# Tensor engine's feed-forward up-projection: device loop over the four column passes replaced by build-time unrolling

A Trainium2 kernel in raw Bass, reviewed for correctness before it was run.

## The reference

~~~python
import math
import jax
import jax.numpy as jnp
from jax import lax
import numpy as np
D_MODEL = 2048
BATCH = 1
SEQ = 256
DEPTH = 2
HEAD_DIM = 128
N_SLOTS = D_MODEL // HEAD_DIM
N_EVEN = (DEPTH + 1) // 2
N_ODD = DEPTH // 2
NSA_HEADS = 8
NSA_GROUPS = 2
NSA_HPG = NSA_HEADS // NSA_GROUPS
CMP_BLOCK = 32
CMP_STRIDE = 16
CMP_HIDDEN = 256
SEL_BLOCK = 64
SEL_TOP_N = 16
WINDOW = 512
MLA_HEADS = 8
MLA_Q_RANK = 512
MLA_KV_RANK = 256
MLA_NOPE = 128
MLA_ROPE = 64
MLA_V = 128
DSA_HEADS = 16
DSA_KV_HEADS = 4
IDX_HEADS = 16
IDX_DIM = 64
IDX_ROPE = 32
DSA_TOPK_MAX = 256
REL_BUCKETS = 32
REL_MAX_DIST = 128
FFN_HIDDEN = 4096
CONV_WIDTH = 3
ROPE_THETA = 10000.0
EPS = 1e-6
Q_BLOCK = 128
NEG = -1e30
FORCE = 1e9
EVEN_COLS = NSA_HEADS * HEAD_DIM + 6 * NSA_GROUPS * HEAD_DIM + 3 * NSA_HEADS + MLA_Q_RANK + MLA_KV_RANK + MLA_ROPE
EVEN_OUT = NSA_HEADS * HEAD_DIM + MLA_HEADS * MLA_V
ODD_COLS = DSA_HEADS * HEAD_DIM + 2 * DSA_KV_HEADS * HEAD_DIM + IDX_HEADS * IDX_DIM + IDX_DIM + IDX_HEADS
ODD_OUT = DSA_HEADS * HEAD_DIM
kernel_name = "hybrid_nsa_mla_dsa_convffn"
def _offsets(sizes):
    return [int(v) for v in np.cumsum(sizes)[:-1]]
def rms_norm(x, g):
    xf = x.astype(jnp.float32)
    y = xf * lax.rsqrt(jnp.mean(xf * xf, axis=-1, keepdims=True) + EPS)
    return (y * g.astype(jnp.float32)).astype(x.dtype)
def masked_softmax(logits, mask):
    lf = jnp.where(mask, logits.astype(jnp.float32), NEG)
    p = jax.nn.softmax(lf, axis=-1)
    return p * jnp.any(mask, axis=-1, keepdims=True)
def t5_bucket(dist):
    n = jnp.maximum(dist, 0)
    max_exact = REL_BUCKETS // 2
    nf = jnp.maximum(n, 1).astype(jnp.float32)
    large = max_exact + (jnp.log(nf / max_exact) / math.log(REL_MAX_DIST / max_exact)
                         * (REL_BUCKETS - max_exact)).astype(jnp.int32)
    large = jnp.minimum(large, REL_BUCKETS - 1)
    return jnp.where(n < max_exact, n, large)
def rope_tables(seq_len, dim):
    half = dim // 2
    inv = ROPE_THETA ** (-jnp.arange(half, dtype=jnp.float32) / half)
    ang = jnp.arange(seq_len, dtype=jnp.float32)[:, None] * inv[None, :]
    return jnp.cos(ang), jnp.sin(ang)
def apply_rope(x, cos, sin):
    half = x.shape[-1] // 2
    x1 = x[..., :half].astype(jnp.float32)
    x2 = x[..., half:].astype(jnp.float32)
    return jnp.concatenate([x1 * cos - x2 * sin, x1 * sin + x2 * cos], axis=-1).astype(x.dtype)
def ada_modulate(c, w, b):
    m = jax.nn.silu(c) @ w + b
    shift, scale, gate = jnp.split(m, 3, axis=-1)
    return shift[:, None], scale[:, None], gate[:, None]
def compress(x, pe, w1, b1, w2, b2):
    B_, S_, G_, d = x.shape
    ch = x.reshape(B_, S_ // CMP_STRIDE, CMP_STRIDE, G_, d)
    blk = jnp.concatenate([ch[:, :-1], ch[:, 1:]], axis=2) + pe[None, None, :, None, :]
    nc = blk.shape[1]
    flat = jnp.moveaxis(blk, 3, 2).reshape(B_, nc, G_, CMP_BLOCK * d)
    return jax.nn.gelu(flat @ w1 + b1) @ w2 + b2
def nsa_attention(q, k_cmp, v_cmp, k_slc, v_slc, k_win, v_win, gates, tbl):
    B_, S_, H_, d = q.shape
    G_, hpg = NSA_GROUPS, NSA_HPG
    nc = k_cmp.shape[1]
    ns = S_ // SEL_BLOCK
    n_sel = min(SEL_TOP_N, ns)
    nk_sel = n_sel * SEL_BLOCK
    scale = d ** -0.5
    cmp_start = jnp.arange(nc) * CMP_STRIDE
    cmp_end = cmp_start + CMP_BLOCK - 1
    blk_ids = jnp.arange(ns)
    sel_start = blk_ids * SEL_BLOCK
    overlap = jnp.clip(jnp.minimum(cmp_start[:, None] + CMP_BLOCK, sel_start[None, :] + SEL_BLOCK)
                       - jnp.maximum(cmp_start[:, None], sel_start[None, :]), 0, None
                       ).astype(jnp.float32) / CMP_BLOCK
    ks_blocks = k_slc.reshape(B_, ns, SEL_BLOCK, G_, d).transpose(0, 3, 1, 2, 4)
    vs_blocks = v_slc.reshape(B_, ns, SEL_BLOCK, G_, d).transpose(0, 3, 1, 2, 4)
    kw_pad = jnp.pad(k_win, ((0, 0), (WINDOW, 0), (0, 0), (0, 0)))
    vw_pad = jnp.pad(v_win, ((0, 0), (WINDOW, 0), (0, 0), (0, 0)))
    tbl_heads = tbl.reshape(REL_BUCKETS, G_, hpg)
    tbl_g = tbl_heads.transpose(1, 0, 2)
    b_ix = jnp.arange(B_)[:, None, None, None]
    g_ix = jnp.arange(G_)[None, :, None, None]
    off_blk = jnp.arange(SEL_BLOCK)
    off_win = jnp.arange(Q_BLOCK + WINDOW)
    def block(bi):
        q0 = bi * Q_BLOCK
        t = q0 + jnp.arange(Q_BLOCK)
        qb = lax.dynamic_slice_in_dim(q, q0, Q_BLOCK, axis=1).reshape(B_, Q_BLOCK, G_, hpg, d)
        gb = jax.nn.sigmoid(lax.dynamic_slice_in_dim(gates, q0, Q_BLOCK, axis=1).astype(jnp.float32)
                            ).reshape(B_, Q_BLOCK, G_, hpg, 3)
        dist_c = t[:, None] - cmp_end[None, :]
        bias_c = tbl_heads[t5_bucket(dist_c)].transpose(2, 3, 0, 1)
        s_c = jnp.einsum('bqghd,bkgd->bghqk', qb, k_cmp) * scale + bias_c
        p_c = masked_softmax(s_c, dist_c >= 0)
        o_c = jnp.einsum('bghqk,bkgd->bqghd', p_c.astype(v_cmp.dtype), v_cmp)
        imp = jnp.einsum('bghqk,kn->bgqn', p_c, overlap)
        tb = t // SEL_BLOCK
        forced = (blk_ids[None, :] == 0) | (blk_ids[None, :] == tb[:, None]) | (blk_ids[None, :] == tb[:, None] - 1)
        causal_blk = sel_start[None, :] <= t[:, None]
        score = jnp.where(forced, FORCE, jnp.where(causal_blk, imp, NEG))
        _, idx = lax.top_k(score, n_sel)
        k_g = ks_blocks[b_ix, g_ix, idx].reshape(B_, G_, Q_BLOCK, nk_sel, d)
        v_g = vs_blocks[b_ix, g_ix, idx].reshape(B_, G_, Q_BLOCK, nk_sel, d)
        pos_s = (idx[..., None] * SEL_BLOCK + off_blk).reshape(B_, G_, Q_BLOCK, nk_sel)
        dist_s = t[None, None, :, None] - pos_s
        bias_s = jnp.moveaxis(tbl_g[g_ix, t5_bucket(dist_s)], -1, 2)
        s_s = jnp.einsum('bqghd,bgqkd->bghqk', qb, k_g) * scale + bias_s
        p_s = masked_softmax(s_s, (dist_s >= 0)[:, :, None])
        o_s = jnp.einsum('bghqk,bgqkd->bqghd', p_s.astype(v_g.dtype), v_g)
        kw = lax.dynamic_slice_in_dim(kw_pad, q0, Q_BLOCK + WINDOW, axis=1)
        vw = lax.dynamic_slice_in_dim(vw_pad, q0, Q_BLOCK + WINDOW, axis=1)
        pos_w = q0 - WINDOW + off_win
        dist_w = t[:, None] - pos_w[None, :]
        mask_w = (pos_w[None, :] >= 0) & (dist_w >= 0) & (dist_w < WINDOW)
        bias_w = tbl_heads[t5_bucket(dist_w)].transpose(2, 3, 0, 1)
        s_w = jnp.einsum('bqghd,bkgd->bghqk', qb, kw) * scale + bias_w
        p_w = masked_softmax(s_w, mask_w)
        o_w = jnp.einsum('bghqk,bkgd->bqghd', p_w.astype(vw.dtype), vw)
        o = gb[..., 0:1] * o_c + gb[..., 1:2] * o_s + gb[..., 2:3] * o_w
        return o.reshape(B_, Q_BLOCK, H_ * d).astype(q.dtype)
    out = lax.map(block, jnp.arange(S_ // Q_BLOCK))
    return out.transpose(1, 0, 2, 3).reshape(B_, S_, H_ * d)
def mla_attention(q_nope, q_pe, k_nope, k_pe, v):
    B_, S_, H_, _ = q_nope.shape
    dv = v.shape[-1]
    scale = (MLA_NOPE + MLA_ROPE) ** -0.5
    kpos = jnp.arange(S_)
    def block(bi):
        q0 = bi * Q_BLOCK
        t = q0 + jnp.arange(Q_BLOCK)
        qn = lax.dynamic_slice_in_dim(q_nope, q0, Q_BLOCK, axis=1)
        qr = lax.dynamic_slice_in_dim(q_pe, q0, Q_BLOCK, axis=1)
        s = (jnp.einsum('bqhd,bkhd->bhqk', qn, k_nope) + jnp.einsum('bqhd,bkd->bhqk', qr, k_pe)) * scale
        p = masked_softmax(s, kpos[None, :] <= t[:, None])
        o = jnp.einsum('bhqk,bkhd->bqhd', p.astype(v.dtype), v)
        return o.reshape(B_, Q_BLOCK, H_ * dv)
    out = lax.map(block, jnp.arange(S_ // Q_BLOCK))
    return out.transpose(1, 0, 2, 3).reshape(B_, S_, H_ * dv)
def dsa_attention(q, k, v, iq, ik, iw, tbl):
    B_, S_, H_, d = q.shape
    kvh = k.shape[2]
    hpg = H_ // kvh
    k_sel = min(DSA_TOPK_MAX, S_ // 4)
    scale = d ** -0.5
    kpos = jnp.arange(S_)
    b_ix = jnp.arange(B_)[:, None, None]
    def block(bi):
        q0 = bi * Q_BLOCK
        t = q0 + jnp.arange(Q_BLOCK)
        iqb = lax.dynamic_slice_in_dim(iq, q0, Q_BLOCK, axis=1)
        iwb = lax.dynamic_slice_in_dim(iw, q0, Q_BLOCK, axis=1).astype(jnp.float32)
        rel = jax.nn.relu(jnp.einsum('bqhd,bkd->bqhk', iqb, ik).astype(jnp.float32))
        score = jnp.einsum('bqhk,bqh->bqk', rel, iwb)
        score = jnp.where(kpos[None, None, :] <= t[None, :, None], score, NEG)
        _, idx = lax.top_k(score, k_sel)
        kg = k[b_ix, idx]
        vg = v[b_ix, idx]
        dist = t[None, :, None] - idx
        bias = tbl[t5_bucket(dist)].reshape(B_, Q_BLOCK, k_sel, kvh, hpg).transpose(0, 3, 4, 1, 2)
        qb = lax.dynamic_slice_in_dim(q, q0, Q_BLOCK, axis=1).reshape(B_, Q_BLOCK, kvh, hpg, d)
        s = jnp.einsum('bqghd,bqkgd->bghqk', qb, kg) * scale + bias
        p = masked_softmax(s, (dist >= 0)[:, None, None])
        o = jnp.einsum('bghqk,bqkgd->bqghd', p.astype(vg.dtype), vg)
        return o.reshape(B_, Q_BLOCK, H_ * d)
    out = lax.map(block, jnp.arange(S_ // Q_BLOCK))
    return out.transpose(1, 0, 2, 3).reshape(B_, S_, H_ * d)
def even_mixer(h, rel_bias, w_in, w_out, nsa_qk_g, cmp_pe, cmp_w1, cmp_b1, cmp_w2, cmp_b2,
               mla_q_norm_g, mla_kv_norm_g, mla_w_uq, mla_w_ukv, mla_nope_g, mla_rope_g):
    B_, S_, _ = h.shape
    proj = h @ w_in
    sizes = (NSA_HEADS * HEAD_DIM, 6 * NSA_GROUPS * HEAD_DIM, 3 * NSA_HEADS, MLA_Q_RANK, MLA_KV_RANK, MLA_ROPE)
    q_n, kv_n, gate_n, cq, ckv, kpe = jnp.split(proj, _offsets(sizes), axis=-1)
    q_n = rms_norm(q_n.reshape(B_, S_, NSA_HEADS, HEAD_DIM), nsa_qk_g[0])
    kv_n = kv_n.reshape(B_, S_, 6, NSA_GROUPS, HEAD_DIM)
    k_cmp = rms_norm(compress(kv_n[:, :, 0], cmp_pe[0], cmp_w1[0], cmp_b1[0], cmp_w2[0], cmp_b2[0]), nsa_qk_g[1])
    v_cmp = compress(kv_n[:, :, 1], cmp_pe[1], cmp_w1[1], cmp_b1[1], cmp_w2[1], cmp_b2[1])
    k_slc = rms_norm(kv_n[:, :, 2], nsa_qk_g[1])
    k_win = rms_norm(kv_n[:, :, 4], nsa_qk_g[1])
    gates = gate_n.reshape(B_, S_, NSA_HEADS, 3)
    o_nsa = nsa_attention(q_n, k_cmp, v_cmp, k_slc, kv_n[:, :, 3], k_win, kv_n[:, :, 5], gates,
                          rel_bias[:, :NSA_HEADS])
    qf = (rms_norm(cq, mla_q_norm_g) @ mla_w_uq).reshape(B_, S_, MLA_HEADS, MLA_NOPE + MLA_ROPE)
    kvf = (rms_norm(ckv, mla_kv_norm_g) @ mla_w_ukv).reshape(B_, S_, MLA_HEADS, MLA_NOPE + MLA_V)
    cos, sin = rope_tables(S_, MLA_ROPE)
    q_nope = rms_norm(qf[..., :MLA_NOPE], mla_nope_g[0])
    q_pe = apply_rope(rms_norm(qf[..., MLA_NOPE:], mla_rope_g[0]), cos[:, None], sin[:, None])
    k_nope = rms_norm(kvf[..., :MLA_NOPE], mla_nope_g[1])
    k_pe = apply_rope(rms_norm(kpe, mla_rope_g[1]), cos, sin)
    o_mla = mla_attention(q_nope, q_pe, k_nope, k_pe, kvf[..., MLA_NOPE:])
    return jnp.concatenate([o_nsa, o_mla], axis=-1) @ w_out
def odd_mixer(h, rel_bias, w_in, w_out, qk_g):
    B_, S_, _ = h.shape
    proj = h @ w_in
    sizes = (DSA_HEADS * HEAD_DIM, DSA_KV_HEADS * HEAD_DIM, DSA_KV_HEADS * HEAD_DIM, IDX_HEADS * IDX_DIM, IDX_DIM, IDX_HEADS)
    q, k, v, iq, ik, iw = jnp.split(proj, _offsets(sizes), axis=-1)
    q = rms_norm(q.reshape(B_, S_, DSA_HEADS, HEAD_DIM), qk_g[0])
    k = rms_norm(k.reshape(B_, S_, DSA_KV_HEADS, HEAD_DIM), qk_g[1])
    v = v.reshape(B_, S_, DSA_KV_HEADS, HEAD_DIM)
    cos, sin = rope_tables(S_, IDX_ROPE)
    iq = iq.reshape(B_, S_, IDX_HEADS, IDX_DIM)
    iq = jnp.concatenate([apply_rope(iq[..., :IDX_ROPE], cos[:, None], sin[:, None]), iq[..., IDX_ROPE:]], axis=-1) * (IDX_DIM ** -0.5)
    ik = jnp.concatenate([apply_rope(ik[..., :IDX_ROPE], cos, sin), ik[..., IDX_ROPE:]], axis=-1)
    iw = iw * (IDX_HEADS ** -0.5)
    return dsa_attention(q, k, v, iq, ik, iw, rel_bias) @ w_out
def conv_ffn(h, w_up, conv_w, conv_b, w_down):
    S_ = h.shape[1]
    u = h @ w_up
    up = jnp.pad(u, ((0, 0), (CONV_WIDTH - 1, 0), (0, 0)))
    u = sum(conv_w[j] * up[:, j:j + S_] for j in range(CONV_WIDTH)) + conv_b
    gate, val = jnp.split(u, 2, axis=-1)
    return (jax.nn.silu(gate) * val) @ w_down
def setup_inputs(seed: int = 0) -> dict:
    key = jax.random.key(seed)
    ks = jax.random.split(key, 32)
    def w(k, shape, fan_in, mult=1.0):
        return jax.random.normal(k, shape, jnp.float32) * (mult * fan_in ** -0.5)
    def gain(k, shape):
        return 1.0 + 0.05 * jax.random.normal(k, shape, jnp.float32)
    def bias(k, shape, s=0.02):
        return s * jax.random.normal(k, shape, jnp.float32)
    D = D_MODEL
    return {
        "x": jax.random.normal(ks[0], (BATCH, SEQ, D), jnp.float32),
        "c": jax.random.normal(ks[1], (BATCH, D), jnp.float32),
        "rel_bias": bias(ks[2], (REL_BUCKETS, N_SLOTS), 0.5),
        "ada_w": w(ks[3], (DEPTH, 2, D, 3 * D), D, 0.5),
        "ada_b": bias(ks[4], (DEPTH, 2, 3 * D)),
        "norm_g": gain(ks[5], (DEPTH, 2, D)),
        "ev_w_in": w(ks[6], (N_EVEN, D, EVEN_COLS), D),
        "ev_w_out": w(ks[7], (N_EVEN, EVEN_OUT, D), EVEN_OUT),
        "nsa_qk_g": gain(ks[8], (N_EVEN, 2, HEAD_DIM)),
        "cmp_pe": bias(ks[9], (N_EVEN, 2, CMP_BLOCK, HEAD_DIM), 0.1),
        "cmp_w1": w(ks[10], (N_EVEN, 2, CMP_BLOCK * HEAD_DIM, CMP_HIDDEN), CMP_BLOCK * HEAD_DIM),
        "cmp_b1": bias(ks[11], (N_EVEN, 2, CMP_HIDDEN)),
        "cmp_w2": w(ks[12], (N_EVEN, 2, CMP_HIDDEN, HEAD_DIM), CMP_HIDDEN),
        "cmp_b2": bias(ks[13], (N_EVEN, 2, HEAD_DIM)),
        "mla_q_norm_g": gain(ks[14], (N_EVEN, MLA_Q_RANK)),
        "mla_kv_norm_g": gain(ks[15], (N_EVEN, MLA_KV_RANK)),
        "mla_w_uq": w(ks[16], (N_EVEN, MLA_Q_RANK, MLA_HEADS * (MLA_NOPE + MLA_ROPE)), MLA_Q_RANK),
        "mla_w_ukv": w(ks[17], (N_EVEN, MLA_KV_RANK, MLA_HEADS * (MLA_NOPE + MLA_V)), MLA_KV_RANK),
        "mla_nope_g": gain(ks[18], (N_EVEN, 2, MLA_NOPE)),
        "mla_rope_g": gain(ks[19], (N_EVEN, 2, MLA_ROPE)),
        "od_w_in": w(ks[20], (N_ODD, D, ODD_COLS), D),
        "od_w_out": w(ks[21], (N_ODD, ODD_OUT, D), ODD_OUT),
        "dsa_qk_g": gain(ks[22], (N_ODD, 2, HEAD_DIM)),
        "ffn_w_up": w(ks[23], (DEPTH, D, 2 * FFN_HIDDEN), D),
        "ffn_conv_w": w(ks[24], (DEPTH, CONV_WIDTH, 2 * FFN_HIDDEN), CONV_WIDTH),
        "ffn_conv_b": bias(ks[25], (DEPTH, 2 * FFN_HIDDEN)),
        "ffn_w_down": w(ks[26], (DEPTH, FFN_HIDDEN, D), FFN_HIDDEN),
    }
def reference(x, c, rel_bias, ada_w, ada_b, norm_g, ev_w_in, ev_w_out, nsa_qk_g, cmp_pe, cmp_w1, cmp_b1,
              cmp_w2, cmp_b2, mla_q_norm_g, mla_kv_norm_g, mla_w_uq, mla_w_ukv, mla_nope_g, mla_rope_g,
              od_w_in, od_w_out, dsa_qk_g, ffn_w_up, ffn_conv_w, ffn_conv_b, ffn_w_down):
    for i in range(DEPTH):
        j = i // 2
        shift, scale, gate = ada_modulate(c, ada_w[i, 0], ada_b[i, 0])
        h = rms_norm(x, norm_g[i, 0]) * (1.0 + scale) + shift
        if i % 2 == 0:
            mix = even_mixer(h, rel_bias, ev_w_in[j], ev_w_out[j], nsa_qk_g[j], cmp_pe[j], cmp_w1[j],
                             cmp_b1[j], cmp_w2[j], cmp_b2[j], mla_q_norm_g[j], mla_kv_norm_g[j],
                             mla_w_uq[j], mla_w_ukv[j], mla_nope_g[j], mla_rope_g[j])
        else:
            mix = odd_mixer(h, rel_bias, od_w_in[j], od_w_out[j], dsa_qk_g[j])
        x = x + gate * mix
        shift, scale, gate = ada_modulate(c, ada_w[i, 1], ada_b[i, 1])
        h = rms_norm(x, norm_g[i, 1]) * (1.0 + scale) + shift
        x = x + gate * conv_ffn(h, ffn_w_up[i], ffn_conv_w[i], ffn_conv_b[i], ffn_w_down[i])
    return x
_drawn_inputs = setup_inputs
def setup_inputs(seed=0):
    import zlib
    import numpy as np
    out = dict(_drawn_inputs(seed))
    spreads = {}
    factors = {'nsa_qk_g': 8.0,
     'cmp_pe': 6.564,
     'cmp_b1': 8.0,
     'cmp_b2': 8.0,
     'mla_q_norm_g': 8.0,
     'mla_kv_norm_g': 8.0,
     'mla_nope_g': 8.0,
     'mla_rope_g': 8.0,
     'dsa_qk_g': 8.0,
     'ffn_conv_b': 5.931,
     'rel_bias': 3.278}
    for name, (base, spread) in spreads.items():
        noise = np.random.default_rng([zlib.crc32(name.encode()), seed]).standard_normal(out[name].shape)
        drawn = base * np.exp(spread * noise) if base else spread * noise
        out[name] = jnp.asarray(drawn.astype(out[name].dtype))
    for name, factor in factors.items():
        out[name] = (out[name] * factor).astype(out[name].dtype)
    return out
~~~

## The kernel before

This version passed the check below.

Parts that the change does not touch are left out, as marked.

~~~python
import math
from contextlib import ExitStack, contextmanager
import numpy as np
import concourse.bass as bass
from concourse import mybir
F32 = mybir.dt.float32
F32R = mybir.dt.float32r
ALU = mybir.AluOpType
ACT = mybir.ActivationFunctionType
AX_X = mybir.AxisListType.X
P = 128
D = 2048
S = 256
ST = S // P
KT = D // P
HD = 128
NSA_H, NSA_G, MLA_H, DSA_H, DSA_KV = 8, 2, 8, 16, 4
Q_RANK, KV_RANK, ROPE = 512, 256, 64
IDX_H, IDX_D, IDX_ROPE = 16, 64, 32
BANK_TURNS = (0, 2, 1, 3)
BIAS_BANKS = (4, 5, 6, 7, 2, 0, 1, 3)
TOPK = min(256, S // 4)
CMP_BLOCK, CMP_STRIDE, CMP_HID = 32, 16, 256
NCMP = S // CMP_STRIDE - 1
FFN = 4096
FT = FFN // P
BUCKETS, SLOTS, MAX_DIST = 32, 16, 128
EPS, NEG = 1e-6, -1e30
TAKEN = -3e38
E_Q, E_KV, E_GATE = 0, NSA_H * HD, NSA_H * HD + 6 * NSA_G * HD
E_CQ = E_GATE + 3 * NSA_H
E_CKV, E_KPE = E_CQ + Q_RANK, E_CQ + Q_RANK + KV_RANK
E_COLS = E_KPE + ROPE
O_K = DSA_H * HD
O_V = O_K + DSA_KV * HD
O_IQ = O_V + DSA_KV * HD
O_IK = O_IQ + IDX_H * IDX_D
O_IW = O_IK + IDX_D
O_COLS = O_IW + IDX_H
NB = 512
UK = 1
LATENT = E_COLS - E_GATE
EV_BLOCKS = ((E_KV, NB), (E_KV + NB, NB), (E_KV + 2 * NB, NB), (E_GATE, LATENT // 2), (E_GATE + LATENT // 2, LATENT // 2), (0, NB), (NB, NB))
EV_ADA = (6, 11, 16, 20, 24, 28, 32, 43, 47, 51, 55, 61, 67, 71, 75, 79, 83, 87, 98, 102, 105, 108)
OD_BLOCKS = ((O_IQ, NB), (O_IQ + NB, 296), (O_IQ + NB + 296, 296), (O_K, NB), (0, NB), (NB, NB), (2 * NB, NB), (3 * NB, NB), (O_V, NB))
OD_NORMED = (3, 4, 5, 6, 7)
EARLY_GATE = 8
OD_ADA = (6, 10, 14, 18, 22, 31, 40, 48, 52, 61, 64, 67, 74, 86, 110, 114, 119, 124, 130, 135)
RING = 8
UNIT = UK * NB
ROWS = {}
# ... lines 52 to 56 left out
ROWS_A = _at
PE_COL = P
CW_COL = 2 * P
CB_COL = CW_COL + 2 * 3 * 2 * FT
PRM = CB_COL + 2 * 2 * FT
C_ID, C_CAUSAL = 0, P
C_CMASK = C_CAUSAL + S
C_VALID = C_CMASK + ST * NCMP
# ... lines 65 to 68 left out
C_COLS = C_SIN32 + ST * IDX_ROPE // 2
FWD0 = S - 1
FWD = 2 * S
def constants():
# ... lines 73 to 97 left out
    fold = np.tile(np.eye(32, dtype=np.float32), (4, 1))
# ... lines 99 to 102 left out
class Lane:
# ... lines 104 to 109 left out
    def after(self):
        if self.last is not None:
            self.eng.wait_ge(self.last[0].handle, self.last[1])
    @contextmanager
    def loop(self, start, end, per, tail):
        base = {s: s.n for s in per}
        assert base[tail] > 0
        self.after()
        with self.eng.Fori(start, end) as i:
            for s, k in per.items():
                s.n = base[s] + (i - start) * k
# ... lines 121 to 125 left out
NATIVE = "ev_mid"
AHEAD = 6
# ... lines 128 to 144 left out
def trunk_program(nc, x, c, rel_bias, ada_w, ada_b, norm_g, ev_w_in, ev_w_out, nsa_qk_g, cmp_pe, cmp_w1, cmp_b1,
# ... lines 146 to 148 left out
    PLAN, SKIPPED = weight_plan()
    MIX, MIX_LATE = even_middle()
# ... lines 151 to 155 left out
    PAIRS_BEFORE = {(0, "in"): 0, (1, "in"): 8, (1, "out"): 16, (2, "in"): 32, (3, "in"): 40, (3, "out"): 48}
    GATE_SUMS = (0, 2, 3, 5, 6)
    ctx = ExitStack()
    with ctx:
        def sb(name, shape, dt=F32):
            return ctx.enter_context(nc.sbuf_tensor(name, shape, dt))
        def sem(name):
            return ctx.enter_context(nc.semaphore(name))
# ... lines 164 to 166 left out
        with nc.sbuf_tensor("hT", [P, KT, S], F32) as hT:
# ... lines 168 to 173 left out
        with nc.sbuf_tensor("ring", [P, RING, UNIT], F32) as ring:
# ... lines 175 to 192 left out
        NORMED = ST * O_COLS
        SPLIT = NORMED + ST * D
        def layout(*tensors):
            with ExitStack() as region:
                return [region.enter_context(nc.sbuf_tensor(*t)) for t in tensors]
# ... lines 198 to 215 left out
        ps = ctx.enter_context(nc.psum_tensor("ps", [P, 8, 512], F32))
# ... lines 217 to 222 left out
        KVF = MLA_H * 2 * HD
        QF = MLA_H * (HD + ROPE)
# ... lines 225 to 265 left out
        acc_bias = sem("acc_bias")
        unit_used = sig("unit_used")
        dve_s = sig("dve_s")
        ada_used = sig("ada_used")
# ... lines 270 to 296 left out
        def wsrc(w, k0, kn, c0, n):
            return w[k0 * P:(k0 + kn) * P, c0:c0 + n] if isinstance(c0, int) else w[k0 * P:(k0 + kn) * P, bass.ds(c0, n)]
        n_params = [0]
        STAGE_IN = ("ev_in", "up0", "od_in", "up1")
        FIRST_MOD, DIRECT = 2 * KT, 4
        MOD_PASSES = (0, 4, 0, 4)
        ONE, TWO = [(0, 1, 0), (1, 1, 0)], [(0, 2, 0), (1, 2, 0), (0, 2, 1), (1, 2, 1)]
        GATE4 = [(2, 4, k) for k in range(4)]
        MOD_PASS = ([], GATE4 + TWO, [], GATE4)
        MOD_REST = ([(2, k) for k in range(KT)] + [(t, k) for k in range(KT) for t in (0, 1)],
                    [(t, k) for k in range(8, KT) for t in (0, 1)],
                    [(2, k) for k in range(KT)] + [(t, k) for k in range(KT) for t in (0, 1)], [])
        GATE_UNITS = (KT, 4 * 8, KT, KT)
# ... lines 310 to 321 left out
        CLEARED = (2, 5, 8, 11, 12)
        EV_MEANS = ((0, 8), (8, 14), (16, 24), (24, 32))
# ... lines 324 to 327 left out
        CMP_REST = 0
        def unit_in_step(n_sub, m):
            return m % 2 == 1 or m in (8, 16, 24) if n_sub == 0 else m % 4 != 3
        EV_UNITS = []
        for h in range(NSA_H):
            EV_UNITS += [("slc", h), ("win", h), ("cmp", h), ("mla", h)]
        OD_UNITS = [("dsa", h) for h in range(DSA_H)]
# ... lines 335 to 342 left out
        class Att:
            def __init__(self, tag, units):
# ... lines 345 to 354 left out
                self.o_hi, self.o_lo = sig(f"{tag}_o_hi"), sig(f"{tag}_o_lo")
                self.last_of = [n for n in range(len(units)) if n + 1 == len(units) or self.qh[n + 1] != self.qh[n]]
                self.first_of = [0] + [n + 1 for n in self.last_of[:-1]]
                self.kt = [h + (NSA_H if kind == "mla" else 0) for kind, h in (units[n] for n in self.first_of)]
        EVA, ODA = Att("ev", EV_UNITS), Att("od", OD_UNITS)
        LAG = 3
        S_B, T_B, O_B, Q_B = 4, 5, 6, 7
# ... lines 362 to 384 left out
        SPLIT_AT, PRODUCT_AT = 4, 6
# ... lines 386 to 393 left out
        def _(sp):
# ... lines 395 to 421 left out
            def unit(idx, u, src, dst):
                if not (isinstance(idx, int) and idx < RING):
                    sp.wait_ge(unit_used.handle, idx - (RING - 1))
                sp.dma_start(dst, src).then_inc(landed[u % RING], 16)
            def matrix(first, w, units, c0, n, idx_extra=0):
# ... lines 427 to 444 left out
            def narrow(name, w, units):
                with sp.Fori(0, 2) as i:
                    for b in range(2):
                        matrix(PLAN[name] + units * b, w, units, i * (2 * NB) + b * NB, NB, i * (2 * units))
# ... lines 449 to 455 left out
            def up(name, w):
                with sp.Fori(0, 4) as i:
                    for s in range(2):
                        for gv in range(2):
# ... lines 460 to 474 left out
        def _(pool):
# ... lines 476 to 484 left out
            def load(m, n, t, k, extra=0):
                slot, landed_, _ = mod_slot(m)
                slots = 4 if m < FIRST_MOD else 2
                if not (isinstance(extra, int) and m < slots):
                    pool.wait_ge(ada_used.handle, extra + (m - slots + 1) - (DIRECT if m >= FIRST_MOD else 0))
                l = n if t == 2 else n + 1
                w = ada_w[l // 2, l % 2]
                src = w[k * P:(k + 1) * P, t * D:(t + 1) * D] if isinstance(k, int) else w[bass.ds(k * P, P), t * D:(t + 1) * D]
                pool.dma_start(slot, src).then_inc(landed_, 16)
            for m in range(4):
# ... lines 495 to 499 left out
            for n in range(4):
# ... lines 501 to 508 left out
                if MOD_PASSES[n] > 0:
                    with pool.Fori(0, MOD_PASSES[n]) as i:
                        for j, (t, step, k) in enumerate(MOD_PASS[n]):
                            load(first_mod(n) + j, n, t, i * step + k, i * per)
# ... lines 513 to 538 left out
        def pe_attention(pe, lane, att, product, in_front):
            units, qh = att.units, att.qh
            def queries(n):
                if n >= len(units) or n not in att.first_of:
                    return
                q = qh[n]
# ... lines 545 to 560 left out
            def rotary(n):
                if n >= len(units) or units[n][0] != "mla":
                    return
                h = units[n][1]
# ... lines 565 to 615 left out
            def values(n):
# ... lines 617 to 628 left out
                else:
# ... lines 630 to 633 left out
                    late = ps[:, O_B, P:S]
                    if first and not last:
                        nc.tensor.matmul(o, v(0), PT[:, n % 2, 0:S], start=True, stop=False)
                        ins = nc.tensor.matmul(late, v(1), PT[:, n % 2, 2 * P:3 * P], start=False, stop=False)
# ... lines 638 to 662 left out
        def _(pe):
# ... lines 664 to 732 left out
                        for t in range(ST):
                            ins = nc.tensor.transpose(ps[:, turn_bank(n, b), k * S + t * P:k * S + (t + 1) * P],
                                                      xn[:, t, (2 * b + k) * P:(2 * b + k + 1) * P], ident)
                    lane.done(ins, xT)
            def parts_of(hi, lo):
                return tuple((lambda k, t, x=x: x[:, k, t * P:(t + 1) * P]) for x in (hi, lo))
            def parts_of_heads(att):
                return (lambda k, t: head_hi(att, att.kt.index(k), t)), (lambda k, t: hT_lo[:, k, t * P:(t + 1) * P])
            h_parts, act_parts = parts_of(hT_hi, hT_lo), parts_of(act_hi, act_lo)
            def rows_block(name, first, units, n, bank, left, extra=0, pairs_before=None, part=None):
                for u in range(*(part or (0, units))):
                    g = PLAN[name] + first + u
                    if pairs_before is not None:
                        pe.wait_ge(h_lo.handle, pairs_before + u // 2 + 1)
                    w_hi, w_lo = (r[:, g % RING, 0:UK * n].rearrange("p (k n) -> p k n", k=UK)
                                  for r in (ring_hi, ring_lo))
                    for k in range(UK):
                        start, stop = u == 0 and k == 0, u == units - 1 and k == UK - 1
                        pe.wait_ge(hi_ok.handle, extra * UK + nth(name, first + u, k))
                        for t in range(ST):
                            o = ps[:, bank + t, 0:n]
                            hi, lo = (x(u * UK + k, t) for x in left)
                            nc.tensor.matmul(o, hi, w_hi[:, k, :], start=start, stop=False)
                            nc.tensor.matmul(o, lo, w_hi[:, k, :], start=False, stop=False)
                        pe.wait_ge(lo_ok.handle, extra * UK + nth(name, first + u, k))
                        for t in range(ST):
                            ins = nc.tensor.matmul(ps[:, bank + t, 0:n], left[0](u * UK + k, t), w_lo[:, k, :], start=False, stop=stop)
                    lane.done(ins, unit_used)
            def gate_rows(n, js=range(4)):
                pe.wait_ge(ada_used.handle, first_used(n) + GATE_UNITS[n])
                for j in js:
                    ins = nc.tensor.matmul(ps[:, (6 + j % 2) if n % 2 == 0 else 4 + j, :], ones[:, :], acc[:, 2, j * NB:(j + 1) * NB],
                                           start=True, stop=True)
                lane.done(ins, gate_red)
            def warm(products, bank):
                for _ in range(products):
                    nc.tensor.matmul(ps[:, bank, :], ones[:, :], con[:, 0:NB], start=True, stop=True)
            def keep_warm(n):
                bank = 3 if n % 2 == 0 else 1
                pe.wait_ge(res_out.handle, 4 * n + (2 if n % 2 == 0 else 3))
                warm(6, bank)
            def head_product(name, att, left):
                def product(q, b):
                    kt, at, start, stop = att.kt[q], 2 * q + b, q == 0, q == KT - 1
                    w_hi, w_lo = (x[:, (PLAN[name] + at) % RING, :] for x in (ring_hi, ring_lo))
                    pe.wait_ge(hi_ok.handle, nth(name, at, 0))
                    for t in range(ST):
                        hi, lo = (x(kt, t) for x in left)
                        nc.tensor.matmul(ps[:, 2 * b + t, :], hi, w_hi, start=start, stop=False)
                        nc.tensor.matmul(ps[:, 2 * b + t, :], lo, w_hi, start=False, stop=False)
                    pe.wait_ge(lo_ok.handle, nth(name, at, 0))
                    for t in range(ST):
                        ins = nc.tensor.matmul(ps[:, 2 * b + t, :], left[0](kt, t), w_lo, start=False, stop=stop)
                    lane.done(ins, unit_used)
                return product
            def turn_compressed():
                for g in range(NSA_G):
                    ins = nc.tensor.transpose(ps[:, 6, g * NCMP:(g + 1) * NCMP], kc[:, g * HD:(g + 1) * HD], con[0:NCMP, C_ID:C_ID + NCMP])
                lane.done(ins, kc_T)
                pe.wait_ge(kcT_ok.handle, 1)
            def heads_out(name, n, att):
                left = parts_of_heads(att)
                pe_attention(pe, lane, att, head_product(name, att, left), {2: turn_compressed} if n == 0 else {})
                gate_rows(n, range(0, 2))
                rows_block(name, 2 * KT, KT, NB, 4, left, part=(0, 6))
                pe.wait_ge(gate_ok.handle, 4 * n + 2)
                gate_rows(n, range(2, 4))
                rows_block(name, 2 * KT, KT, NB, 4, left, part=(6, KT))
                pe.wait_ge(gate_ok.handle, 4 * n + 4)
                pe.wait_ge(res_out.handle, 4 * n + 1)
                rows_block(name, 3 * KT, KT, NB, 0, left, part=(0, 7))
                column_sums(n + 1)
                rows_block(name, 3 * KT, KT, NB, 0, left, part=(7, 12))
                column_turn(n + 1)
                rows_block(name, 3 * KT, KT, NB, 0, left, part=(12, KT))
                keep_warm(n)
            def down(name, n):
                rows_block(name, 0, FT, NB, 0, act_parts, pairs_before=PAIRS_BEFORE[n, "out"])
                pe.wait_ge(up_pair.handle, 32 * (n // 2 + 1))
                gate_rows(n)
                rows_block(name, FT, FT, NB, 2, act_parts)
                for b in range(2):
                    pe.wait_ge(res_out.handle, 4 * n + 1 + b)
                    if b == 0 or n == 3:
                        rows_block(name, FT * (2 + b), FT, NB, 2 * b, act_parts)
                    else:
                        pe.wait_ge(gate_ok.handle, 4 * (n + 1))
                        column_sums(n + 1)
                        rows_block(name, FT * (2 + b), FT, NB, 2 * b, act_parts, part=(0, 6))
                        column_turn(n + 1)
                        rows_block(name, FT * (2 + b), FT, NB, 2 * b, act_parts, part=(6, FT))
                        keep_warm(n)
            def up(name, f):
                def one_pass(i):
                    for s in range(2):
                        if f > 0 or not isinstance(i, int):
                            pe.wait_ge(up_pair.handle, i * 8 + (32 * f + 4 * s - 4))
                        for gv in range(2):
                            for u in range(KT):
                                at = 2 * KT * s + KT * gv + u
                                g = PLAN[name] + at
                                if isinstance(i, int) and at in (2, 4):
                                    normed(2 * f + 1, (5 + at // 2,))
                                if isinstance(i, int) and at < KT:
                                    pe.wait_ge(h_lo.handle, PAIRS_BEFORE[2 * f + 1, "in"] + u // 2 + 1)
                                w_hi, w_lo = (r[:, g % RING, :].rearrange("p (k n) -> p k n", k=UK) for r in (ring_hi, ring_lo))
                                for k in range(UK):
                                    kt = u * UK + k
                                    o = [ps[:, 4 * s + 2 * gv + q // 2, (q % 2) * S:(q % 2 + 1) * S] for q in range(4)]
                                    pe.wait_ge(hi_ok.handle, i * (4 * KT) + nth(name, at, k))
                                    for q in range(4):
                                        hi = w_hi[:, k, q * P:(q + 1) * P]
                                        start = u == 0 and k == 0 and q % 2 == 0
                                        nc.tensor.matmul(o[q], hi, hT_hi[:, kt, :], start=start, stop=False, skip_group_check=True)
                                        nc.tensor.matmul(o[q], hi, hT_lo[:, kt, :], start=False, stop=False, skip_group_check=True)
                                    pe.wait_ge(lo_ok.handle, i * (4 * KT) + nth(name, at, k))
                                    for q in range(4):
                                        ins = nc.tensor.matmul(o[q], w_lo[:, k, q * P:(q + 1) * P], hT_hi[:, kt, :], start=False,
                                                               stop=u == KT - 1, skip_group_check=True)
                                lane.done(ins, unit_used)
                one_pass(0)
                with lane.loop(1, 4, {unit_used: 4 * KT}, unit_used) as i:
                    one_pass(i)
            def even_in():
                def beside(i):
                    if i == 30:
                        pe.wait_ge(proj_out.handle, 1)
                        for a in range(2):
                            for g in range(NSA_G):
                                for t in range(ST):
                                    ins = nc.tensor.transpose(ps[:, 6 + a, g * S + t * P:g * S + (t + 1) * P],
                                                              ev[:, t, kv_col(a, g):kv_col(a, g) + HD], ident)
                        lane.done(ins, ek_T)
                    if i == 76:
                        pe.wait_ge(flat_ok.handle, 10)
                        pe.wait_ge(ev_nrm.handle, 4)
                        for j, (which, g) in enumerate(((2, 0), (2, 1), (4, 0), (4, 1))):
                            for t in range(ST):
                                ins = nc.tensor.transpose(ps[:, 6 + j // 2, (j % 2) * S + t * P:(j % 2) * S + (t + 1) * P],
                                                          ev[:, t, kv_col(which, g):kv_col(which, g) + HD], ident)
                        lane.done(ins, ek_T)
                    if i == 105:
                        pe.wait_ge(ev_nrm.handle, 12)
                        for b in range(2):
                            latent_turn(4 + b, E_CQ + 2 * b * P)
                for j, (c0, n) in enumerate(EV_BLOCKS):
                    if j >= 2:
                        pe.wait_ge(proj_out.handle, j - 1)
                    for u in range(KT):
                        beside(KT * j + u)
                        rows_block("ev_in", KT * j, KT, n, 2 * (j % 2), h_parts, pairs_before=PAIRS_BEFORE[0, "in"] if j == 0 else None,
                                   part=(u, u + 1))
            def latent_turn(bank, col):
                for k in range(2):
                    for t in range(ST):
                        ins = nc.tensor.transpose(ps[:, bank, k * S + t * P:k * S + (t + 1) * P],
                                                  ev[:, t, col + k * P:col + (k + 1) * P], ident)
                lane.done(ins, ek_T)
            def even_mixer():
                pe.wait_ge(ek_ok.handle, 4)
                latent_turn(5, E_CKV)
                pe.wait_ge(proj_out.handle, 6)
                for t in range(ST):
                    ins = nc.tensor.transpose(ps[0:ROPE, 3, t * P:(t + 1) * P], ev[:, t, E_KPE:E_KPE + ROPE], ident)
                lane.done(ins, ek_T)
                def fold(a):
                    pe.wait_ge(quarter_ok.handle, a + 1)
                    for hc in range(2):
                        ins = nc.tensor.matmul(ps[:, 7, (2 * a + hc) * 32:(2 * a + hc) * 32 + NSA_G * NCMP],
                                               quarters[:, a, hc * P:(hc + 1) * P], fold4[:, 0:NSA_G * NCMP], start=True, stop=True)
                    lane.done(ins, fold_mm)
                def mix(units):
                    for kind, a, u in units:
                        g = mix_end(kind, a, u) - 1
                        if (kind, a, u) == ("cmp", 1, 0):
                            pe.wait_ge(ek_ok.handle, 9)
                        if (kind, a, u) == ("cmp", 1, 8):
                            fold(0)
                        if kind == "mla" and u == 0 and a < 2:
                            pe.wait_ge(proj_out.handle if a == 0 else ek_ok.handle, 7 if a == 0 else 9)
                        if kind == "mla" and a >= 2 and u == 0:
                            pe.wait_ge(mla_out.handle, a - 1)
                        wait_unit(g)
                        if kind == "cmp":
                            w = ring[:, g % RING, :].rearrange("p (l n) -> p l n", l=2)
                            for l in range(2):
                                at = 2 * u + l
                                rows_at = 32 * (at % 4)
                                ins = nc.tensor.matmul(ps[rows_at:rows_at + 32, 4 + a, 0:CMP_HID], flat[:, a, at, :], w[:, l, :],
                                                       start=at < 4, stop=at >= CMP_BLOCK - 4)
                        else:
                            w = ring[:, g % RING, :].rearrange("p (k n) -> p k n", k=UK)
                            first, tiles = (0, Q_RANK // P) if a < 3 else (12, KV_RANK // P)
                            for k in range(UK):
                                kt = u * UK + k
                                for t in range(ST):
                                    left = (cqT if a < 3 else hT)[:, first + kt, t * P:(t + 1) * P]
                                    ins = nc.tensor.matmul(ps[:, 2 * (a % 2) + t, :], left, w[:, k, :],
                                                           start=kt == 0, stop=kt == tiles - 1)
                        lane.done(ins, unit_used)
                mix(MIX)
                mix(MIX_LATE[:2])
                fold(1)
                mix(MIX_LATE[2:4])
                pe.wait_ge(hid_ok.handle, 4)
                for a in range(2):
                    for g in range(NSA_G):
                        o = ps[0:NCMP, 4 + a, g * HD:(g + 1) * HD]
                        for hc in range(2):
                            nc.tensor.matmul(o, hid[:, a, hc, g * NCMP:(g + 1) * NCMP], w2[:, a, hc, :], start=hc == 0, stop=False)
                        ins = nc.tensor.matmul(o, ones[0:1, 0:NCMP], b2[0:1, a * HD:(a + 1) * HD], start=False, stop=True)
                lane.done(ins, kc_T)
                mix(MIX_LATE[4:])
                pe.wait_ge(kc_ok.handle, 2)
                pe.wait_ge(vc_ok.handle, 1)
                pe.wait_ge(gates_ok.handle, 1)
                pe.wait_ge(ev_nrm.handle, 16)
# ... lines 950 to 1022 left out
        def _(act):
            lane = Lane(act)
            def run(sig_, out_, in_, f, chain=False, **kw):
                if chain:
                    lane.after()
                ins = nc.scalar.activation(out_, in_, f, **kw)
                if sig_ is not None:
                    lane.done(ins, sig_)
            def x_squares(b, scratch=sgate, half=None):
                for t in range(ST):
                    if half is not None and t == 0:
                        act.wait_ge(res_half.handle, half)
                    if half is not None and t == 1:
                        act.wait_ge(res_out.handle, 4 * half)
                    run(xsq, scratch[:, 0:2, :].rearrange("p b s -> p (b s)"), x_sb[:, t, b * NB:(b + 1) * NB], ACT.Square, chain=True,
# ... lines 1038 to 1115 left out
            def down(name, n, next_name):
# ... lines 1117 to 1129 left out
                for b in range(3):
# ... lines 1131 to 1137 left out
                    else:
                        highs(name, (b + 1) * units + AHEAD + 10, min((b + 2) * units + AHEAD + 10, 4 * units))
                if next_name is not None:
                    highs(next_name, 0, 4)
            def squares(sig_, col, src, width):
                run(sig_, scr[:, 0:width], src, ACT.Square, chain=True, scale=width ** -0.5, accum_out=st[:, col:col + 1])
            def attention(att, name, in_front):
                units, qh = att.units, att.qh
                def queries(n):
                    if n >= len(units) or n not in att.first_of:
                        return
                    q = qh[n]
# ... lines 1150 to 1178 left out
                def rounded(n):
                    q = head_at(att, n, LAG + 2)
                    if q is not None:
                        act.wait_ge(att.o_ok.handle, n - LAG - 1)
                        raw = hT[:, att.kt[q], :]
# ... lines 1184 to 1186 left out
                for n in range(len(units) + LAG + 2):
# ... lines 1188 to 1194 left out
                    q = head_at(att, n, SPLIT_AT)
                    if q is not None:
                        highs(name, 2 * q, 2 * q + 2)
                    if n < len(units):
                        exps(n)
            def even_in():
                def blk(j):
                    c0, n = EV_BLOCKS[j]
                    act.wait_ge(unit_used.handle, PLAN["ev_in"] + KT * (j + 1))
                    for t in range(ST):
                        run(proj_out if t == 1 else None, ev[:, t, c0:c0 + n], ps[:, 2 * (j % 2) + t, 0:n], ACT.Copy)
# ... lines 1206 to 1239 left out
            def even_mixer():
# ... lines 1241 to 1260 left out
                def quarter(a):
                    act.wait_ge(unit_used.handle, mix_end("cmp", a, 15))
                    run(quarter_ok, quarters[:, a, :], ps[:, 4 + a, 0:CMP_HID], ACT.Copy)
                def mla_evict(b):
                    act.wait_ge(unit_used.handle, mix_end("mla", b, 3 if b < 3 else 1))
                    for t in range(ST):
                        d = qf[:, t, b * NB:(b + 1) * NB] if b < 3 else kvf[:, t, (b - 3) * NB:(b - 2) * NB]
# ... lines 1268 to 1310 left out
            def odd_in():
                def blk(j):
                    c0, n = OD_BLOCKS[j]
                    act.wait_ge(unit_used.handle, PLAN["od_in"] + KT * (j + 1))
                    for t in range(ST):
                        run(proj_out if t == 1 else None, od[:, t, c0:c0 + n], ps[:, 2 * (j % 2) + t, 0:n], ACT.Copy)
# ... lines 1317 to 1363 left out
            def up_tile(f, before, r, s, extra=0):
                q, b = BANK_TURNS[r], r % 2
                if not (isinstance(extra, int) and f == 0 and before < 2):
                    act.wait_ge(up_pair.handle, extra + (32 * f + before - 1))
                for gv in range(2):
# ... lines 1369 to 1373 left out
            def up(name, f):
                def one_pass(i):
                    for s in range(2):
                        first = isinstance(i, int) and s == 0
                        for u in range(2 * KT):
                            if not (first and u < AHEAD):
                                high(name, 2 * KT * s + u, i * (4 * KT))
                            if not first and u % 8 == 5:
                                if u == 5:
                                    act.wait_ge(cw_ok.handle, i * 4 + (16 * f + 2 * s))
                                    act.wait_ge(unit_used.handle, i * (4 * KT) + (PLAN[name] + 2 * KT * s))
                                up_tile(f, 4 * s - 4 + u // 8, u // 8, 1 - s, i * 8)
                one_pass(0)
                with lane.loop(1, 4, {hi_ok: 4 * KT * UK, up_conv: 8, up_silu: 8}, hi_ok) as i:
                    one_pass(i)
                highs(f"down{f}", 0, AHEAD)
                act.wait_ge(cw_ok.handle, 16 * (f + 1))
                act.wait_ge(unit_used.handle, PLAN[name] + 16 * KT)
            for n in range(4):
                normed(n)
# ... lines 1394 to 1405 left out
        def _(dve):
            lane = Lane(dve)
            v = nc.vector
            def put(ins, sig_=None):
                lane.done(ins, sig_ if sig_ is not None else dve_s)
            def mod_unit(m, t, col, extra=0):
                slot, landed_, before = mod_slot(m)
# ... lines 1413 to 1438 left out
            def loop_cs(n, i):
                k = len(MOD_PASS[n]) // 2 - 2
                lane.after()
                for at, c_ in ((0, 4), (4, k)):
                    if c_ > 0:
                        put(v.tensor_copy(cs_now[:, at:at + c_], cs[:, 0:c_] if isinstance(i, int) else cs[:, bass.ds(i * c_, c_)]))
            def loop_unit(n, j, i):
                t, _, k = MOD_PASS[n][j]
# ... lines 1447 to 1521 left out
            def residual(name, n, units, b):
                if b == 0 or (n % 2 == 0 and b == 2):
                    dve.wait_ge(gate_ok.handle, 4 * n + (2 if n % 2 == 0 and b == 0 else 4))
                heads = n % 2 == 0
                dve.wait_ge(unit_used.handle, PLAN[name] + units * (2 if heads and b == 0 else b + 1))
                cols, bank = slice(b * NB, (b + 1) * NB), (0, 2, 4 if heads else 0, 0 if heads else 2)[b]
                lane.after()
# ... lines 1529 to 1553 left out
            def down(name, n, next_name):
# ... lines 1555 to 1579 left out
                more(3 * units + AHEAD + 8, 4 * units)
                if next_name is not None:
                    lows(next_name, 0, 2)
                if n < 3:
                    squares_sum(n + 1)
                residual(name, n, units, 3)
                if next_name is not None:
                    lows(next_name, 2, 3)
            def rotate(x1, x2, cos, sin, tmp, sig_):
# ... lines 1589 to 1599 left out
            def attention(att, name, n_sub, in_front):
# ... lines 1601 to 1628 left out
                def remainder(n):
                    q = head_at(att, n, LAG + 2)
                    if q is not None:
                        dve.wait_ge(att.o_hi.handle, q + 1)
                        put(v.tensor_tensor(hT_lo[:, att.kt[q], :].rearrange("p (t s) -> p t s", t=ST),
                                            hT[:, att.kt[q], :].rearrange("p (t s) -> p t s", t=ST),
                                            head_both(att, q).bitcast(F32), ALU.subtract), att.o_lo)
                for n in range(len(units) + LAG + 3):
# ... lines 1637 to 1643 left out
                    q = head_at(att, n, SPLIT_AT + 1)
                    if q is not None:
                        lows(name, 2 * q, 2 * q + 2)
                    if unit_in_step(n_sub, n):
# ... lines 1648 to 1853 left out
            def up(name, f):
# ... lines 1855 to 1859 left out
                def four(i, step, at):
                    return slice(at, at + 4) if isinstance(i, int) else bass.ds(i * step + at, 4)
                def one_pass(i):
                    loop_cs(n, i)
                    j = 0
                    for s in range(2):
                        first = isinstance(i, int) and s == 0
                        put(v.tensor_copy(cw_now[:, s, 0:3, :, :], cw4[:, :, :, four(i, 8, 4 * s)]), cw_ok)
                        put(v.tensor_copy(cw_now[:, s, 3, :, :], cb3[:, :, four(i, 8, 4 * s)]), cw_ok)
                        for u in range(2 * KT):
                            if not (first and u < AHEAD):
                                low(name, 2 * KT * s + u, i * (4 * KT))
                            if not first and u % 8 == 5:
                                at = 4 * s - 4 + BANK_TURNS[u // 8]
                                dst = actF[:, at * S:(at + 1) * S] if isinstance(i, int) else actF[:, bass.ds(i * (8 * S) + at * S, S)]
                                up_tile(f, 4 * s - 4 + u // 8, u // 8, 1 - s, dst, i * 8)
                            if u % 8 == 1 and due(u // 8, 4, per // 2):
                                loop_unit(n, j, i)
                                j += 1
                one_pass(0)
                with lane.loop(1, 4, {dve_s: (2 if n < 3 else 1) + 8 * 3, cw_ok: 4, gconv: 8, up_pair: 8, lo_ok: 4 * KT * UK, ada_used: per}, lo_ok) as i:
                    one_pass(i)
                lows(f"down{f}", 0, AHEAD)
            first_sums()
# ... lines 1884 to 1898 left out
INPUTS = ["x", "c", "rel_bias", "ada_w", "ada_b", "norm_g", "ev_w_in", "ev_w_out", "nsa_qk_g", "cmp_pe", "cmp_w1", "cmp_b1",
          "cmp_w2", "cmp_b2", "mla_q_norm_g", "mla_kv_norm_g", "mla_w_uq", "mla_w_ukv", "mla_nope_g", "mla_rope_g",
          "od_w_in", "od_w_out", "dsa_qk_g", "ffn_w_up", "ffn_conv_w", "ffn_conv_b", "ffn_w_down"]
def kernel(**inputs):
    import concourse.bacc as bacc
    from concourse.bass_utils import run_bass_kernel_spmd
    nc = bacc.Bacc("TRN2", target_bir_lowering=False, num_devices=1)
    arrays = {n: np.ascontiguousarray(inputs[n]) for n in INPUTS} | constants()
    aps = {n: nc.dram_tensor(f"in_{n}", a.shape, mybir.dt.from_np(a.dtype), kind="ExternalInput").ap() for n, a in arrays.items()}
    out = nc.dram_tensor("out", (1, S, D), F32, kind="ExternalOutput").ap()
# ... lines 1909 to 1912 left out
~~~

## The change

The tensor engine ran pass 0 of the up projection as straight code and passes 1 to 3 in a device loop whose index fed the semaphore thresholds. The change emits all four passes as straight code, so every threshold becomes a constant and the loop's register arithmetic, back edge and entry wait disappear. Conditions that told the first pass apart by the type of `i` now test its value. The other engines keep their own loops and meet the same semaphore counts.

~~~diff
--- before.py
+++ after.py
@@ -824,17 +824,17 @@
                         keep_warm(n)
             def up(name, f):
                 def one_pass(i):
                     for s in range(2):
-                        if f > 0 or not isinstance(i, int):
+                        if f > 0 or i > 0 or s > 0:
                             pe.wait_ge(up_pair.handle, i * 8 + (32 * f + 4 * s - 4))
                         for gv in range(2):
                             for u in range(KT):
                                 at = 2 * KT * s + KT * gv + u
                                 g = PLAN[name] + at
-                                if isinstance(i, int) and at in (2, 4):
+                                if i == 0 and at in (2, 4):
                                     normed(2 * f + 1, (5 + at // 2,))
-                                if isinstance(i, int) and at < KT:
+                                if i == 0 and at < KT:
                                     pe.wait_ge(h_lo.handle, PAIRS_BEFORE[2 * f + 1, "in"] + u // 2 + 1)
                                 w_hi, w_lo = (r[:, g % RING, :].rearrange("p (k n) -> p k n", k=UK) for r in (ring_hi, ring_lo))
                                 for k in range(UK):
                                     kt = u * UK + k
@@ -849,10 +849,9 @@
                                     for q in range(4):
                                         ins = nc.tensor.matmul(o[q], w_lo[:, k, q * P:(q + 1) * P], hT_hi[:, kt, :], start=False,
                                                                stop=u == KT - 1, skip_group_check=True)
                                 lane.done(ins, unit_used)
-                one_pass(0)
-                with lane.loop(1, 4, {unit_used: 4 * KT}, unit_used) as i:
+                for i in range(4):
                     one_pass(i)
             def even_in():
                 def beside(i):
                     if i == 30:
~~~

## The check

The check is the build for the chip, then a run in the instruction-level simulator with its race detector on. The run must end, and the outputs must be finite and agree with the reference within bounds. The ways it can end:

A. it passes
B. a data race: two accesses to the same memory (SBUF, PSUM or DRAM) that nothing orders, a PSUM bank conflict among them
C. a semaphore race: a wait that different increments can meet, or an increment or clear that is not ordered with a wait and can change what the wait sees
D. deadlock or hang: instructions wait on each other for ever, whether the build finds the cycle, the simulator stops, or the run times out
E. NaN or inf turns up in an output or on the way
F. wrong values: finite, but they differ from the reference by more than the check allows
G. a read of memory that was never written or still holds another tile's data, or an access out of bounds
H. the build refuses the kernel: no space, an operand or instruction that the hardware rules do not allow, or a check of the builder such as low-precision accumulation
I. the chip stops the program with an error

## The review, before the run

**Which passes run.** `one_pass(0)` and the loop over 1 to 3 become `for i in range(4)`, so passes 0, 1, 2, 3 run once each. `isinstance(i, int)` was true only for pass 0. A conversion that kept it would repeat `normed` and the first-pass waits in every trip. The two uses that guard `normed` and the `h_lo` waits became `i == 0`, so the norm turns at `at in (2, 4)` and the `h_lo` waits stay in pass 0.

**PSUM reuse, `up_pair`.** This place deserves the least trust, because the guard was rewritten: `if f > 0 or i > 0 or s > 0`. The threshold is `i * 8 + (32 * f + 4 * s - 4)`.
- f=0, i=0, s=0: skipped, as before. The value would have been -4.
- f=0, i=0, s=1: a new wait for 0. It is met at once, where the old code had no wait.
- f=0, i=1: 4 and 8. i=2: 12 and 16. i=3: 20 and 24.
- f=1: 28 and 32 in pass 0, up to 52 and 56 in pass 3.

Half s writes banks 4s to 4s+3, and eight pairs finish per pass. Before s=0 of pass i, the four pairs from s=0 of pass i-1 must be drained, which is 8(i-1)+4 = 8i-4. Before s=1 the count is 8i. Both match, so no matmul meets a read of the same bank. A wait for zero is harmless: the counter starts there and no increment is needed. A builder that refuses zero is a small remaining risk.

**`unit_used`.** One increment per unit gives 2·2·16 = 64 per pass, the old loop's `4 * KT`. Four passes give 256, which is what ACT waits for at the end with `PLAN[name] + 16 * KT`. The Python count now advances through `lane.done` instead of the loop's base expression. SP, ACT and DVE compute thresholds from `PLAN` and their own index, not from PE's loop.

**Weight ring.** `g = PLAN[name] + at` omits `i * 64`, but 64 is a multiple of `RING` = 8, so `g % RING` names the right slot in every pass. The fill waits `i * (4 * KT) + nth(name, at, k)` on `hi_ok` and `lo_ok` evaluate to the old values. SP refills a slot only after `unit_used`, whose increment sits on the unit's last matmul.

**Lost ordering.** `lane.loop` called `self.after()`, making PE wait for its own earlier work. PE's matmuls complete in program order, as the Trainium skill's TensorE page states. `rows_block` already runs long unrolled streams without such a wait. The cross-engine hazards of the pass's matmuls have their own waits: `h_lo`, `hi_ok`, `lo_ok`, `up_pair`. Nothing visible leaned on the loop-entry wait.

**Other engines.** ACT, DVE, SP and Pool keep their loops. Each loop belongs to one engine, and trip counts already differ between engines, so PE needs no matching loop. The increments PE posts come in the same order, so no deadlock is introduced.

**Accumulation.** `start` is set on the first product of the even q of each bank. The odd q then finds its bits clear and overwrites, which fits the bank-wide clear in the Trainium skill's PSUM page. `stop` and the operand order are unchanged, so the sums are the same.

**Size.** One pass has 64 units of 12 matmuls, 768 in all. There were two emitted copies per layer and there are now four, so about 3,070 more matmuls across both layers. `down` and the projections are already fully unrolled, and no extra SBUF or PSUM is taken. The dynamic work is unchanged.

**Shapes and reads.** No access pattern in the pass used `i`. All slices, dtypes and tensors are as before, so there are no new uninitialised or out-of-bounds reads.

Chances: A 94%, B 1.5%, C 1%, D 1%, E 0.2%, F 0.6%, G 0.2%, H 1.3%, I 0.2%.

Forecast: A.

## The result

The version passed the check. It also gave the right result on a Trainium2 chip.

## An earlier try

An earlier version of this change failed with a data race:

~~~text
PsumBankConflict: PSUM bank conflict (core 0): Activation READ(ps) and the earlier PE WRITE(ps) both use PSUM bank 4, partitions 0-31, and nothing orders them: the earlier instruction is PE instruction #2547 and engine Activation is only synchronized with PE instructions through #2522. Two engines may not access one 2048-byte PSUM bank within the same 32-partition quadrant at the same time, reads included and whether or not their bytes overlap (here partitions 0-127 on PE and 0-127 on Activation): the bank is one single-ported RAM per partition and the hardware does not arbitrate. On trn2 the NEFF runs to completion and NRT reports TRAINIUM_NC_ERROR_TYPE_PSUM_COLLISION (NRT_EXEC_COMPLETED_WITH_ERR, code 1004), a colliding read can return corrupted data and a colliding Activation or DVE write is mostly dropped; measured for every pairing of a PE write, an Activation read or write and a DVE read or write in one block, clean across quadrants and across banks. Order the two with a semaphore wait, or put them on different banks. (neuron-cc's scheduler fences such pairs, in a pass concourse does not run; Tile serializes the accesses to each PSUM bank.)
[cut]
~~~

From that version to this one:

~~~diff
--- before.py
+++ after.py
@@ -819,27 +819,27 @@
                         pe.wait_ge(gate_ok.handle, 4 * (n + 1))
                         column_sums(n + 1)
                         rows_block(name, FT * (2 + b), FT, NB, 2 * b, act_parts, part=(0, 6))
                         column_turn(n + 1)
                         rows_block(name, FT * (2 + b), FT, NB, 2 * b, act_parts, part=(6, FT))
                         keep_warm(n)
             def up(name, f):
                 def one_pass(i):
                     for s in range(2):
-                        if f > 0 or not isinstance(i, int):
+                        if f > 0 or i > 0 or s > 0:
                             pe.wait_ge(up_pair.handle, i * 8 + (32 * f + 4 * s - 4))
                         for gv in range(2):
                             for u in range(KT):
                                 at = 2 * KT * s + KT * gv + u
                                 g = PLAN[name] + at
-                                if isinstance(i, int) and at in (2, 4):
+                                if i == 0 and at in (2, 4):
                                     normed(2 * f + 1, (5 + at // 2,))
-                                if isinstance(i, int) and at < KT:
+                                if i == 0 and at < KT:
                                     pe.wait_ge(h_lo.handle, PAIRS_BEFORE[2 * f + 1, "in"] + u // 2 + 1)
                                 w_hi, w_lo = (r[:, g % RING, :].rearrange("p (k n) -> p k n", k=UK) for r in (ring_hi, ring_lo))
                                 for k in range(UK):
                                     kt = u * UK + k
                                     o = [ps[:, 4 * s + 2 * gv + q // 2, (q % 2) * S:(q % 2 + 1) * S] for q in range(4)]
                                     pe.wait_ge(hi_ok.handle, i * (4 * KT) + nth(name, at, k))
                                     for q in range(4):
                                         hi = w_hi[:, k, q * P:(q + 1) * P]
                                         start = u == 0 and k == 0 and q % 2 == 0
~~~

## Which parts matter

Each of these was run through the same check:

- the change without its part at lines 828 to 828 (from `if f > 0 or not isinstance(i, int):`) of the kernel before: passed the check
- the change without its part at lines 834 to 836 (from `if isinstance(i, int) and at in (2, 4):`) of the kernel before: failed with a data race ("PsumBankConflict: PSUM bank conflict (core 0): Activation READ(ps) and the earlier PE WRITE(ps) both use PSUM bank 4, partitions 0-31, and nothing orders them: the earlier instruction is PE instruction #2547 and engine Activation is only synchronized with PE instructions through #2522. Two engines may not access one 2048-byte PSUM bank within the same 32-partition quadrant at the same time, reads included and whether or not their bytes overlap (here partitions 0-127 on PE and 0-127 on Activation): the bank is one single-ported RAM per partition and the h")
- the change without its part at lines 853 to 854 (from `one_pass(0)`) of the kernel before: was refused by the build ("ValueError: Cannot take boolean of RuntimeValue at compile time! Try & or | instead /   line 662, in trunk_program: @block.tensor /   line 1019, in _: up(f"up{n // 2}", n // 2)")

## Why

The new version emits passes 0 to 3 as straight code. Three of its parts were each left out in a run, and those runs decide which lines carry it.

**First-pass work, lines 834 to 836: this decides.** `if i == 0 and at in (2, 4):` keeps `normed(2 * f + 1, (5 + at // 2,))` in pass 0. The old test asked whether `i` is an `int`. Once the loop is a Python `for`, that is true in every pass.

The earlier try kept the old test here and at line 828, and failed. The change without only the part at 834 to 836 failed with the same message and the same numbers. So that part alone decides. It also repeats the `h_lo` waits, but a wait touches no PSUM, which leaves the repeated `normed`.

The visible code suggests how. `normed`, whose head is left out, appears to transpose into `turn_bank(n, b)`. At `at` 2 and 4 of pass 0, half 0 has opened only banks 0 and 1, so the turn must avoid those; the message names bank 4. In pass 1 that bank holds sums from the second half of pass 0, which ACT reads at `u % 8 == 5` after waiting for `i * (4 * KT) + (PLAN[name] + 2 * KT * s)` units. That wait covers pass 0 and nothing later.

The numbers fit. The two failing runs differ in the layer-0 `up_pair` waits yet print the same numbers, so a wait seems to take no number. Units 0 and 1 of pass 1 hold 2 × 12 = 24 matmuls. If #2522 is the last matmul of pass 0, #2547 is the first transpose of the repeated turn at `at == 2`. Layer 0's up projection alone has 3,072 matmuls, so #2547 cannot lie in layer 1's. The body of `turn_bank` is left out, so that the turn writes bank 4 is inferred from the message and this fit. The same transposes can also overwrite sums not yet read (no run shows that).

**The `up_pair` wait, line 828.** `if f > 0 or i > 0 or s > 0:` gives 8i - 4 before half 0 and 8i before half 1, which are the pairs drained by then. With the old condition, layer 0 has no `up_pair` wait in any pass, and that version still passed. So in layer 0 the check does not depend on this wait.

A second order can explain it. ACT and DVE take their last tile of a step at u = 29, and their fills for u = 30 and 31 follow in code order. The tensor engine waits for those fills through `hi_ok` and `lo_ok` before it finishes the half. When it turns to the other banks, both engines are past their reads. This rests on engine order and on tile bodies that are left out.

**The loop itself, lines 853 to 854.** With the device loop kept and the new tests in place, the build stops: "Cannot take boolean of RuntimeValue at compile time!". A test such as `i > 0` needs a Python integer, so the value tests and `for i in range(4):` belong together.

**Counts and slots.** Each pass posts 64 `unit_used`, as the loop's `4 * KT` did. 64 is a multiple of `RING` = 8, so `g % RING` still names the right slot. The wait for zero at f = 0, i = 0, s = 1 was accepted. The loop's entry wait `self.after()` is gone, and the pass shows that nothing the check sees needed it.

**Not settled.** No run removed the layer-1 `up_pair` waits. No run shows whether the change is faster.

## On a chip

This version also gave the right result on a Trainium2 chip, so the main question a simulator pass leaves open is answered for that run. One right run does not by itself prove the bank ordering: two unordered accesses collide only if they use the bank at the same time. That proof rests on the waits in the code and on the race detector's pass.

## The review in hindsight

The forecast was right. The deciding step was "A conversion that kept it would repeat `normed` and the first-pass waits in every trip", closed by finding `i == 0` in both places. The earlier try and the run without that part failed exactly there.

One emphasis was misplaced. The review named the rewritten `up_pair` guard as the place of least trust. Its arithmetic and its conclusion were correct, but the run with the old guard passed, so in layer 0 the check does not depend on that wait. The visible ACT and DVE passes hint at this: the last tile comes at u = 29, the fills for u = 30 and 31 come after it, and the tensor engine waits for those fills.

The review also did not say what a repeated `normed` would hit: by the message, bank 4, which still holds sums from the previous pass while ACT reads them.

## What to carry to other kernels

When a device loop is unrolled into a Python loop, look for every test on the type of the index: `isinstance(i, int)` turns from "first pass only" into "always". For each such test, ask what the guarded code writes when it is repeated, and whether the readers' waits cover that write; here a repeated transpose landed in a PSUM bank that another engine was reading. The reverse slip, a value test on a run-time index, was refused by the build here. A guard that looks vital may have a second ordering behind it, and a run without it tells whether the check depends on it, not that the guard may be dropped.
